# A change to a kernel

A Trainium2 kernel in Tile for eight cores. Each change is traced through the code before it is run; then its result is given, and at the end why.

## The inputs

From the reference program:

~~~python
D_MODEL = 1024
BATCH = 1
SEQ = 1024
DEPTH = 1
CHUNK = 64
Q_BLOCK = 128
PLE_DIM = 256
GDN_HEADS = 4
GDN_DK = 128
GDN_DV = 128
GDN_CONV = 4
MLA_HEADS = 4
MLA_NOPE = 128
MLA_ROPE = 64
MLA_V = 128
MLA_Q_LORA = 384
MLA_KV_LORA = 256
ROPE_THETA = 10000.0
D_FF = 2816
FFN_CONV = 3
ALPHA = (2.0 * DEPTH) ** 0.25
BETA = (8.0 * DEPTH) ** -0.25
NORM_EPS = 1e-6
GDN_QK = GDN_HEADS * GDN_DK
GDN_VW = GDN_HEADS * GDN_DV
D_IN = 2 * GDN_QK + 2 * GDN_VW + 2 * GDN_HEADS + MLA_Q_LORA + MLA_KV_LORA + MLA_ROPE
D_MIX = GDN_VW + MLA_HEADS * MLA_V
kernel_name = "hybrid_gdn_mla_convffn_deepnorm"
_drawn_inputs = setup_float32
def setup_float32(seed: int = 0) -> dict:
    key = jax.random.key(0)
    ks = jax.random.split(key, 24)
    f32 = jnp.float32
    L = DEPTH
    def nrm(k, shape, scale):
        return jax.random.normal(k, shape, f32) * scale
    dt = jnp.exp(jax.random.uniform(ks[5], (L, GDN_HEADS), f32, math.log(1e-3), math.log(1e-1)))
    return {
        "x": nrm(ks[0], (BATCH, SEQ, D_MODEL), 1.0),
        "p": nrm(ks[1], (L, BATCH, SEQ, PLE_DIM), 1.0),
        "w_in": nrm(ks[2], (L, D_MODEL, D_IN), D_MODEL ** -0.5),
        "gdn_conv_w": nrm(ks[3], (L, GDN_CONV, 2 * GDN_QK + GDN_VW), GDN_CONV ** -0.5),
        "gdn_a_log": jnp.log(jax.random.uniform(ks[4], (L, GDN_HEADS), f32, 1.0, 16.0)),
        "gdn_dt_bias": dt + jnp.log(-jnp.expm1(-dt)),
        "gdn_norm_g": 1.0 + nrm(ks[6], (L, GDN_DV), 0.02),
        "mla_q_norm_g": 1.0 + nrm(ks[7], (L, MLA_Q_LORA), 0.02),
        "mla_w_q_up": nrm(ks[8], (L, MLA_Q_LORA, MLA_HEADS * (MLA_NOPE + MLA_ROPE)), MLA_Q_LORA ** -0.5),
        "mla_kv_norm_g": 1.0 + nrm(ks[9], (L, MLA_KV_LORA), 0.02),
        "mla_w_kv_up": nrm(ks[10], (L, MLA_KV_LORA, MLA_HEADS * (MLA_NOPE + MLA_V)), MLA_KV_LORA ** -0.5),
        "w_out": nrm(ks[11], (L, D_MIX, D_MODEL), BETA * D_MIX ** -0.5),
        "ln1_g": 1.0 + nrm(ks[12], (L, D_MODEL), 0.02),
        "ln1_b": nrm(ks[13], (L, D_MODEL), 0.02),
        "ffn_w_up": nrm(ks[14], (L, D_MODEL, 2 * D_FF), D_MODEL ** -0.5),
        "ffn_conv_w": nrm(ks[15], (L, FFN_CONV, 2 * D_FF), FFN_CONV ** -0.5),
        "ffn_conv_b": nrm(ks[16], (L, 2 * D_FF), 0.01),
        "ffn_w_down": nrm(ks[17], (L, D_FF, D_MODEL), BETA * D_FF ** -0.5),
        "ple_w_gate": nrm(ks[18], (L, D_MODEL, D_MODEL), D_MODEL ** -0.5),
        "ple_b_gate": nrm(ks[19], (L, D_MODEL), 0.01),
        "ple_w_proj": nrm(ks[20], (L, PLE_DIM, D_MODEL), BETA * PLE_DIM ** -0.5),
        "ln2_g": 1.0 + nrm(ks[21], (L, D_MODEL), 0.02),
        "ln2_b": nrm(ks[22], (L, D_MODEL), 0.02),
    }
def setup_float32(seed=0):
    import zlib
    import numpy as np
    out = dict(_drawn_inputs(seed))
    spreads = {}
    factors = {'gdn_a_log': 2.87,
     'gdn_norm_g': 39.16,
     'mla_q_norm_g': 8.0,
     'mla_kv_norm_g': 8.0,
     'ln1_g': 2.844,
     'ln1_b': 2.722,
     'ffn_conv_b': 8.0,
     'ple_b_gate': 200.0,
     'ln2_g': 20.707,
     'ln2_b': 21.331}
    for name, (base, spread) in spreads.items():
        noise = np.random.default_rng([zlib.crc32(name.encode()), seed]).standard_normal(out[name].shape)
        drawn = base * np.exp(spread * noise) if base else spread * noise
        out[name] = __import__('jax').numpy.asarray(drawn.astype(out[name].dtype))
    for name, factor in factors.items():
        out[name] = (out[name] * factor).astype(out[name].dtype)
    return out
def setup_inputs():
    return {k: jnp.asarray(v).astype(jnp.bfloat16) for k, v in setup_float32(0).items()}
~~~

## The kernel

This version passes the check below. Parts that the changes do not touch are left out, as marked.

~~~python
import ml_dtypes
import numpy as np
import concourse.bass as bass
from concourse import mybir
from concourse.libnrt import PhysicalAddress, get_dma_mask_from_physical, logical_to_physical_core_id
F32 = mybir.dt.float32
BF = mybir.dt.bfloat16
ALU = mybir.AluOpType
ACT = mybir.ActivationFunctionType
AX = mybir.AxisListType
RG = [list(range(8))]
ALPHA = 2.0**0.25
EPS = 1e-6
# ... lines 14 to 21 left out
def _tables():
# ... lines 23 to 29 left out
    mats.append((blk(8) & (s < t)) * 1.0)
    for n in (8, 16, 32, 64):
        mats.append((blk(2 * n) & (t // n % 2 == 0) & (s // n % 2 == 1)) * -1.0)
    constb = _bf(np.concatenate(mats, 1))
    inv = 10000.0 ** (-np.arange(0, 64, 2, dtype=np.float64) / 64)
    ang = np.arange(1024)[:, None] * inv[None, :]
    cos, sin = np.cos(ang), np.sin(ang)
# ... lines 37 to 43 stand in the diff
        for r in range(2):
            mk[c, r] = np.where(key_chunk <= 2 * c + r, 0.0, -BIG)
    ind = np.zeros((2, 4, 128))
    ind[0, :, :64] = 1
    ind[1, :, 64:] = 1
    sel = np.zeros((8, 128, 9))
# ... lines 50 to 56 left out
        self.pool, self.at, self.end = pool, base, end
    def tile(self, shape, dtype, name, bufs=1):
        n = 4 if dtype == F32 else 2
        for d in shape[1:]:
            n *= d
        n = (n + 31) // 32 * 32
        off = self.at
        self.at += n * bufs
        assert self.at <= self.end, (name, self.at, self.end)
        return self.pool.tile(shape, dtype, name=name, offset=off, bufs=bufs), off
def kernel(tc, ins, outs):
    nc = tc.nc
    V, S, G, T = nc.vector, nc.scalar, nc.gpsimd, nc.tensor
    ins = {k: v[tuple(slice(None) for _ in v.shape)] for k, v in ins.items()}
    I = {k: v[0] for k, v in ins.items()}
    pid = nc.sync.partition_id()
    constb_h, ropet_h, ropef_h, mk_h, ind_h, sel_h = [nc.inline_tensor(a, name=f"tbl{i}") for i, a in enumerate(_tables())]
# ... lines 74 to 77 left out
    def mm(out, l, r, start, stop, **kw):
        return T.matmul(out, l, r, start=start, stop=stop, **kw)
    def bc(ap, axis, n):
        a = ap.unsqueeze(axis)
        sh = list(a.shape)
        sh[axis] = n
        return a.to_broadcast(sh)
    nosync = mybir.DependencyInfo(mybir.DependencyClass.NoSync, mybir.DependencyReason.DATA)
    def after(inst, prev):
        tc.add_manual_dep(inst.ins, prev.ins.name, nosync, reason="activation table order")
        return inst
    def last_send():
        return next(i.name for i in reversed(nc.cur_bb.bb.instructions) if type(i).__name__.startswith("InstRemoteDMABroadcast"))
    flat = lambda t: t[:].rearrange("p a b -> p (a b)")
    bulk = []
    def ld(dst, src, behind=None):
        i = nc.sync.dma_start(out=dst, in_=src)
        if behind is not None:
            tc.add_manual_dep(i.ins, behind, sync_dep, reason="leave the queue to the exchange")
        if len(bulk) >= 3:
            tc.add_manual_dep(i.ins, bulk[-3], sync_dep, reason="keep the queue short ahead of the exchanges")
        bulk.append(i.ins.name)
    with tc.sbuf_pool(name="sb", bufs=1) as pool, tc.psum_pool(name="psA", bufs=4) as psA, tc.psum_pool(
        name="psB", bufs=1
    ) as psB:
        def bankA():
            return psA.tile([128, 512], F32, name="bankA")
        def bankB():
            return psB.tile([128, 512], F32, name="bankB", bufs=4, offset=0)
# ... lines 107 to 115 left out
        RA = _Region(pool, oA, oB)
        A = lambda shape, dt, name: RA.tile(shape, dt, name)[0]
        x_t = A([128, 1024], BF, "x_t")
        cb = A([128, 9, 128], BF, "cb")
        sel = A([128, 9], F32, "sel")
        colsE = A([128, 48], F32, "colsE")
        colsF = A([128, 22], F32, "colsF")
        colsL = A([128, 176], F32, "colsL")
        bgate = A([1, 1024], BF, "bgate")
        pp = A([128, 1024], BF, "pp")
# ... lines 126 to 133 stand in the diff
        WUP = [128, 8, 2, 256]
        w_out = at([128, 8, 1024], BF, "w_out", oB)
        w_pg = at([128, 8, 1024], BF, "w_pg", oB + 16 * KB)
        wup, wdn = [None] * 11, [None] * 11
        for j in range(2):
            wup[j] = at(WUP, BF, f"wup{j}", oC + j * 8 * KB)
        w_k = at([128, 8, 512], BF, "w_k", oD)
        w_ab = at([128, 8, 704], BF, "w_ab", oD + 8192)
        w_v = at([128, 8, 512], BF, "w_v", oD + 19584)
        w_q = at([128, 8, 512], BF, "w_q", oD + 27776)
        w_z = at([128, 8, 512], BF, "w_z", oD + 35968)
        def load_wup(j, off=None, behind=None):
            if off is not None:
                wup[j] = at(WUP, BF, f"wup{j}", off)
            for g in range(2):
                c0 = g * 2816 + j * 256
                ld(wup[j][:, :, g, :], I["ffn_w_up"][:, c0 : c0 + 256].rearrange("(k p) n -> p k n", p=128), behind)
        def load_wdn(j, behind=None):
            wdn[j] = at([128, 2, 1024], BF, f"wdn{j}", oE + (j + (j > 4)) * 4 * KB)
            ld(wdn[j][:], I["ffn_w_down"][j * 256 : (j + 1) * 256, :].rearrange("(k p) n -> p k n", p=128), behind)
        eG1, eG2, eM, eC = oE, oE + 31 * KB, oE + 54 * KB, oE + 86 * KB
        R1, R2, RM, RC = (
# ... lines 156 to 160 left out
        G1 = lambda shape, dt, name, bufs=1: R1.tile(shape, dt, name, bufs)[0]
        G2 = lambda shape, dt, name, bufs=1: R2.tile(shape, dt, name, bufs)[0]
        M = lambda shape, dt, name, bufs=1: RM.tile(shape, dt, name, bufs)[0]
        C = lambda shape, dt, name, bufs=1: RC.tile(shape, dt, name, bufs)[0]
        Q4 = [128, 4, 128]
# ... lines 166 to 172 stand in the diff
        pT = C([128, 12, 131], BF, "pT")
        xT = C([128, 8, 131], BF, "xT")
        halo, oHalo = RM.tile([3, 1024], BF, "halo")
        def load_win(tl, a, b, t0=0):
            ld(tl[:, :, t0 : t0 + b - a], I["w_in"][:, a:b].rearrange("(k p) n -> p k n", p=128))
        rowsE = M([48, 128], BF, "rowsE")
        rowsF = M([22, 128], BF, "rowsF")
# ... lines 180 to 183 left out
        qr = M([66, 4, 128], BF, "qr")
# ... lines 185 to 198 left out
        load_win(w_q, 0, 512)
        G.dma_start(out=ad[:, 0, :], in_=ins["gdn_a_log"].to_broadcast([128, 4]))
        G.dma_start(out=ad[:, 1, :], in_=ins["gdn_dt_bias"].to_broadcast([128, 4]))
        G.dma_start(out=rowsF[0:3, :], in_=ins["mla_q_norm_g"].rearrange("o (c f) -> (o c) f", f=128))
        G.dma_start(out=rowsF[3:5, :], in_=ins["mla_kv_norm_g"].rearrange("o (c f) -> (o c) f", f=128))
        G.dma_start(out=rowsF[5:6, :], in_=ins["gdn_norm_g"])
        G.dma_start(out=rowsF[6:14, :], in_=ins["ln1_g"].rearrange("o (c f) -> (o c) f", f=128))
# ... lines 206 to 217 stand in the diff
        def load_w_out(h, behind=None):
            ld(w_out[:, 4 * h : 4 * h + 4, :], I["w_out"][512 * h : 512 * h + 512, :].rearrange("(k p) n -> p k n", p=128), behind)
        def load_w_pg(h, behind=None):
            ld(w_pg[:, 4 * h : 4 * h + 4, :], I["ple_w_gate"][512 * h : 512 * h + 512, :].rearrange("(k p) n -> p k n", p=128), behind)
# ... lines 222 to 256 left out
        f512 = lambda name: pool.tile([128, 512], F32, name=name, tag="f512", offset=oF, bufs=3)
        oF = eG1 + 25 * KB
        def proj(base, wt, bank, grp, st):
            if grp[0] == 0:
                st["ps"] = bank()
            elif grp[0] == 3:
                st["ps"] = bank()
            ps = st["ps"]
            for d in grp:
                n = d % 3
                for k in range(8):
                    mm(ps[:, n * 131 : (n + 1) * 131], wt[:, k, d * 128 : (d + 1) * 128], xT[:, k, :], k == 0, k == 7)
            if grp[-1] == 2:
                V.tensor_copy(pT[:, base : base + 3, :].rearrange("p a b -> p (a b)"), ps[:, 0:393])
            if grp[-1] == 3:
                S.copy(pT[:, base + 3, :], ps[:, 0:131])
        def conv(base, bank, grp, st):
            if grp[0] == 0:
                st["cv"] = bank()
            cv = st["cv"]
# ... lines 277 to 288 stand in the diff
        for k in range(8):
            mm(ps_ab[:, 0:8], xT[:, k, 3:131], w_b8[:, k, :], k == 0, k == 7)
        ab = G1([128, 8], F32, "ab")
        V.tensor_tensor(ab[:, 0:4], ps_ab[:, 0:4], ad[:, 1, :], ALU.add)
# ... lines 293 to 303 left out
        sb = G1([128, 4], F32, "sb")
# ... lines 305 to 329 left out
        i_set6 = after(S.preload_act_table_set("natural_log_exp_and_others"), i_silu)
# ... lines 331 to 346 left out
        V.tensor_tensor(ksb[:], ps_sb[:], flat(kT), ALU.mult)
        kp = G2(Q4, BF, "kp")
        V.tensor_tensor(flat(kp), ksb[:], rk[:], ALU.mult)
        Eq = G2(Q4, BF, "Eq")
        for h in range(4):
            after(S.activation(Eq[:, h, :], ps_rq[:, h * 128 : (h + 1) * 128], ACT.Exp, bias=ngc[:, h : h + 1]), i_set6)
        ex = G2([128, 12], F32, "ex")
# ... lines 354 to 360 stand in the diff
            T.transpose(tbe[:, h, :], Eq[:, h, :], ident)
        El8 = G1(Q4, BF, "El8")
        V.tensor_tensor(El8[:], tbe[:, 0:4, :], bc(cb[:, 4, :], 1, 4), ALU.mult)
        proj(8, w_v, bankB, (3,), sv)
        kvs = M([128, 640], BF, "kvs")
        G.memset(kvs[:, 512:640], 0.0)
        st = M([128, 8], F32, "st")
        kvf = M([128, 320], F32, "kvf")
# ... lines 369 to 375 stand in the diff
            if a == 0:
                pst[nm] = bankB()
            for k in range(a, b):
                mm(pst[nm][:, 0 : c1 - c0], xT[:, k, 3:131], w_ab[:, k, c0:c1], k == 0, k == 7)
        def f_kv():
            f_lat("kv", 6, 8, 384, 704)
# ... lines 382 to 389 stand in the diff
            G.tensor_tensor(rt[:, 1, :], kvf[:, 288:320], sin_, ALU.mult)
            G.tensor_tensor(rt[:, 2, :], kvf[:, 256:288], sin_, ALU.mult)
            G.tensor_tensor(rt[:, 3, :], kvf[:, 288:320], cos_, ALU.mult)
            G.tensor_tensor(kr[:, 0:32], rt[:, 0, :], rt[:, 1, :], ALU.subtract)
            G.tensor_tensor(kr[:, 32:64], rt[:, 2, :], rt[:, 3, :], ALU.add)
# ... lines 395 to 412 left out
        rhsu, oRhsu = R2.tile([128, 4, 256], BF, "rhsu")
        kdq = G2([128, 4, 256], BF, "kdq")
        vT = G2(Q4, BF, "vT")
        qT = G2(Q4, BF, "qT")
        base = G2([128, 4, 256], BF, "base")
        egr, oEgr = R2.tile(Q4, BF, "egr")
        qsq = G2(Q4, BF, "qsq")
        rq = G2([128, 4], F32, "rq")
        ptT = M([128, 2, 128], BF, "ptT")
        def f_tbk():
# ... lines 423 to 427 left out
        def f_r0():
            ps_r0 = bankA()
            for h in range(4):
                o = ps_r0[:, h * 128 : (h + 1) * 128]
                mm(o, gB[:, 0, h, :], Uinc, True, False)
                mm(o, gB[:, 1, h, :], Uinc, False, True)
            S.activation(flat(egr), ps_r0[:], ACT.Exp)
        G.tensor_tensor(base[:, :, 0:128], bc(ident, 1, 4), bc(ex[:, 4:8], 2, 128), ALU.mult)
        def f_tbv():
# ... lines 437 to 443 stand in the diff
                mm(ps_qk[:, h * 128 : (h + 1) * 128], kp[:, h, :], qT[:, h, :], True, True)
            V.tensor_tensor(kdq[:, :, 128:256], ps_qk[:].rearrange("p (a b) -> p a b", b=128), Eq[:], ALU.mult)
        def f_qn():
# ... lines 447 to 471 stand in the diff
            V.tensor_tensor(cqT[:], tbq[:, 0:3, :], bc(colsF[:, 0:3], 2, 128), ALU.mult)
        def f_wkT():
            tbw = tbankB()
            for h in range(4):
                for l in range(2):
                    T.transpose(tbw[:, h * 2 + l, :], w_kv[:, l, h * 256 : h * 256 + 128], ident)
            S.copy(wkT[:], tbw[:])
        def f_qnope():
            ps = bankB()
            for h in range(4):
                for k in range(3):
                    mm(ps[:, h * 128 : (h + 1) * 128], w_qu[:, k, h * 192 : h * 192 + 128], cqT[:, k, :], k == 0, k == 2)
# ... lines 484 to 497 stand in the diff
                mm(ps[:, h * 128 : (h + 1) * 128], wkT[:, h * 2 + l, :], qn[:, h, :], True, True)
            S.activation(qa[:, l].rearrange("p a b -> p (a b)"), ps[:], ACT.Copy, scale=colsF[:, 3 + l : 4 + l])
        ps_zt = {}
        def f_z(a, b):
            if a == 0:
                ps_zt["z"] = bankA()
            for k in range(a, b):
                mm(ps_zt["z"][:], xT[:, k, 3:131], w_z[:, k, :], k == 0, k == 7)
        def f_pp(n):
            if n == 0:
                tb = tbankA()
                for k in range(2):
                    T.transpose(tb[:, k, :], p_t[:, k * 128 : (k + 1) * 128], ident)
                V.tensor_copy(ptT[:], tb[:, 0:2, :])
                return
            ps = bankA()
            for k in range(2):
                mm(ps[:], ptT[:, k, :], w_pp[:, k, (n - 1) * 512 : n * 512], k == 0, k == 1)
            S.copy(pp[:, (n - 1) * 512 : n * 512], ps[:])
# ... lines 517 to 523 stand in the diff
            f_qk()
        fills = [
            (960, lambda: f_lat("kv", 0, 3, 384, 704)),
            (960, lambda: f_lat("kv", 3, 6, 384, 704)),
# ... lines 528 to 553 stand in the diff
            while fills and owed[0] >= fills[0][0] // 2:
                c, fn = fills.pop(0)
                owed[0] -= c
                fn()
            if not fills:
                owed[0] = 0
        P2 = [128, 2, 128]
        fillt(1900)
        ps_g = [bankA(), bankA()]
        for h in range(4):
# ... lines 564 to 569 stand in the diff
        oY = R1.at
        R1.at += 2 * 4 * 512
        oNN = R1.at
        R1.at += 2 * 2 * 1024 + 2 * 512
        assert R1.at <= oF, (R1.at - eG1)
# ... lines 575 to 611 left out
        for p in range(2):
            ps = bankA()
            for d in range(2):
                mm(rg(ps, 0, d), NN[p][:, 1, d, :], NN[p][:, 0, d, :], True, True)
# ... lines 616 to 622 stand in the diff
                mm(ps[:, d * 128 : (d + 1) * 128], W2[p][:, 1, d, :], W2[p][:, 0, d, :], True, True)
# ... lines 624 to 633 stand in the diff
        def blk1(ap, n, odd):
            return ap.rearrange("p (m e n) -> p m e n", e=2, n=n)[:, :, odd, :]
        for l in range(4):
            n = 8 << l
            pair = lambda t: t.rearrange("p (h m n) -> p h m n", h=2, n=n)
            for p in range(2):
                ps = bankA()
# ... lines 641 to 647 stand in the diff
                    X = XX[p][:, kind]
                    o = ps[:, kind * 128 : kind * 128 + 128]
                    if p:
                        mm(o, ident, blocks(X, n, kind), True, False)
# ... lines 652 to 657 left out
                for kind in ((0, 1) if l < 3 else (1,)):
                    X = blocks(XX[p][:, kind], n, kind)
                    o = pair(ps[:, kind * 128 : kind * 128 + 128])
                    if p == 0:
# ... lines 662 to 668 stand in the diff
        uu = G2(Q4, BF, "uu")
        gz = G2(Q4, BF, "gz")
        for p in range(2):
            ps = bankA()
# ... lines 673 to 693 left out
        AB, oAB = R2.tile([128, 8, 192], BF, "AB")
        with tc.collective(replica_groups=RG, shared_outs=[AB[:]], sems=1) as c2:
            (r2,) = c2.sems
            c2.remote_dma_broadcast_einops(AB[:], snd[:], remote_sem=r2, rearrange="R p S f -> S p R f")
            t2 = last_send()
            c2.wait_inc(r2, 16, acquire=[AB[:]])
# ... lines 700 to 718 stand in the diff
            mm(ps[:, 0:64], AB[:, n, 0:128], Sall[:, n, :], True, True)
            return lambda: V.tensor_tensor(Sall[:, n + 1, :], ps[:, 0:64], AB[:, n, 128:192], ALU.add)
        def scores(h):
            sc = xsc[h] = psB.tile([128, 1024], F32, name=f"sc{h % 2}", offset=(h % 2) * 4096)
            for n in range(2):
                o = sc[:, n * 512 : (n + 1) * 512]
                for l in range(2):
                    mm(o, qa[:, l, h, :], KV[:, n * 4 : n * 4 + 4, 256 + l * 128 : 384 + l * 128], l == 0, False)
                mm(o, qr[:, h, :], KR[:, n * 512 : (n + 1) * 512], False, True)
# ... lines 728 to 730 left out
        def sexp(h):
            S.activation(Ps[h], xsc[h][:], ACT.Exp, bias=mx[:, h, 1:2], scale=SC, accum_out=mx[:, h, 2:3])
        def snorm(h):
            V.reciprocal(mx[:, h, 3:4], mx[:, h, 2:3])
            V.tensor_scalar(Ps[h], Ps[h], mx[:, h, 3:4], None, ALU.mult)
        def trans(h):
            tb = xtr[h] = tbankA()
            for r in range(8):
                T.transpose(tb[:, r, :], Ps[h][:, r * 128 : (r + 1) * 128], ident)
        def tcopy(h, eng):
            eng(PT[:, h], xtr[h][:])
        def olat(h):
            ps = xol[h] = bankA()
            for l in range(2):
                for r in range(8):
                    mm(ps[:, l * 128 : (l + 1) * 128], KV[:, r, l * 128 : (l + 1) * 128], PT[:, h, r, :], r == 0, r == 7)
        def oscale(h):
            V.tensor_tensor(
                ol[:, h], xol[h][:, 0:256].rearrange("p (a b) -> p a b", b=128), bc(colsF[:, 3:5], 2, 128), ALU.mult
            )
        def wvup(h):
            ps = bankA()
            for l in range(2):
                mm(ps[:, 0:128], w_kv[:, l, h * 256 + 128 : h * 256 + 256], ol[:, h, l, :], l == 0, l == 1)
            S.copy(catT[:, 4 + h, :], ps[:, 0:128])
        V.tensor_copy(KR[0:64, :].rearrange("p (r f) -> p r f", f=128), KV[0:64, :, 512:640])
# ... lines 757 to 787 stand in the diff
            t3 = last_send()
# ... lines 789 to 825 stand in the diff
            load_wdn(j)
        ps_o = bankA()
        for h in range(4):
            mm(ps_o[:, h * 128 : (h + 1) * 128], kdq[:, h, 128:256], uu[:, h, :], h == 0, False, skip_group_check=True)
        for h in range(4):
            mm(
                ps_o[:, h * 128 : (h + 1) * 128],
                CTt[:, h, :],
                Sin[:, 2 * h : 2 * h + 2, :].rearrange("p a b -> p (a b)"),
                False,
# ... lines 836 to 876 stand in the diff
        mid.__exit__(None, None, None)
        lnbc = at([128, 2, 1024], BF, "lnbc", oE + 20 * KB)
        for n, nm in ((0, "g"), (1, "b")):
            nc.sync.dma_start(out=lnbc[:, n, :], in_=ins["ln1_" + nm].to_broadcast([128, 1024]))
        load_wup(4, oD + 27776)
        load_wdn(2)
        RL = _Region(pool, oE + 48 * KB, eC)
        L = lambda shape, dt, name, bufs=1: RL.tile(shape, dt, name, bufs)[0]
# ... lines 885 to 891 stand in the diff
            V.bn_stats(bs[:, n, :], y1[:, sl])
        f_pp(0)
        f_pp(1)
        f_pp(2)
        warm = bankA()
        for _ in range(5):
# ... lines 898 to 905 stand in the diff
            V.tensor_scalar(xh[:, sl], y1[:, sl], mv[:, 0:1], mv[:, 3:4], ALU.subtract, ALU.mult)
        hW = L([128, 8, 130], BF, "hW")
        tbs = [tbankA(), tbankA()]
        for k in range(8):
            T.transpose(tbs[k // 4][:, k % 4, :], xh[:, k * 128 : (k + 1) * 128], ident)
        for k in (0, 4, 1, 5, 2, 6, 3, 7):
            src = tbs[k // 4][:, k % 4, :]
            if k < 4:
# ... lines 914 to 920 stand in the diff
        with tc.collective(replica_groups=RG, shared_outs=[hr[:]], sems=1) as c4:
            (r4,) = c4.sems
# ... lines 923 to 929 stand in the diff
        load_wup(6, oD + 8192)
        load_wdn(6)
        load_wup(7, eC)
# ... lines 933 to 941 stand in the diff
        hh = L([128, 1024], F32, "hh")
        base2 = hh
        th_ = L([128, 1024], F32, "th_")
        i_hh = G.tensor_tensor(hh[:], xh[:], lnbc[:, 0, :], ALU.mult)
        tc.add_manual_dep(i_hh.ins, t4, nosync, reason="the halo goes first")
        G.tensor_tensor(hh[:], hh[:], lnbc[:, 1, :], ALU.add)
        for n in range(2):
            sl = slice(n * 512, (n + 1) * 512)
            ps = bankA()
# ... lines 951 to 963 stand in the diff
        RL.at = oSg + 768
        def cw(tap, tl):
# ... lines 966 to 976 left out
        for q_, i in enumerate(order):
            ps = bankA()
            us = [pool.tile([128, 128], F32, name=f"u{g_}", bufs=3, offset=oU + g_ * 1536) for g_ in range(2)]
            ubs = [pool.tile([128, 128], BF, name=f"ub{g_}", bufs=3, offset=oUb + g_ * 768) for g_ in range(2)]
# ... lines 981 to 989 left out
            for g_ in range(2):
                tl = g_ * 22 + i
                o = ps[:, g_ * 130 : (g_ + 1) * 130]
                S.activation(us[g_][:], o[:, 2:130], ACT.Identity, scale=cw(2, tl), bias=cbias(tl))
# ... lines 994 to 1000 stand in the diff
                if q_ < 7:
                    down(q_ - 3, 512, 1024)
            if q_ in (5, 8):
                n = (q_ - 5) // 3
                sl = slice(n * 512, (n + 1) * 512)
                after(G.tensor_scalar(th_[:, sl], th_[:, sl], 0.5, 0.5, ALU.mult, ALU.add), i_at)
                G.tensor_tensor(th_[:, sl], th_[:, sl], pp[:, sl], ALU.mult)
            if q_ in (12, 14):
                n = (q_ - 12) // 2
                sl = slice(n * 512, (n + 1) * 512)
# ... lines 1011 to 1022 left out
        y2 = at([128, 1024], F32, "y2", oY1)
        bs2 = L([128, 4, 6], F32, "bs2")
        V.tensor_tensor(y2[:, 0:512], pd[0][:], base2[:, 0:512], ALU.add)
        for n in range(4):
            sl = slice(n * 256, (n + 1) * 256)
            if n > 1:
                V.tensor_tensor(y2[:, sl], pd[1][:, (n - 2) * 256 : (n - 1) * 256], base2[:, sl], ALU.add)
# ... lines 1030 to 1036 stand in the diff
        for n in range(4):
            sl = slice(n * 256, (n + 1) * 256)
            V.scalar_tensor_tensor(y2[:, sl], y2[:, sl], mv[:, 0:1], lnbc2[:, 0, sl], ALU.subtract, ALU.mult)
            V.scalar_tensor_tensor(fins[n][:], y2[:, sl], mv[:, 3:4], lnbc2[:, 1, sl], ALU.mult, ALU.add)
        with tc.collective(replica_groups=RG, shared_outs=[e[:] for e in evs], sems=4) as c5:
            for arm in tc.SwitchCoreId([mybir.EngineType.Pool, mybir.EngineType.SP], n=256):
# ... lines 1043 to 1046 left out
                for n in range(4):
                    c5.remote_dma(
# ... lines 1049 to 1051 left out
                        pid=to.pnc,
# ... lines 1053 to 1059 left out
~~~

## The check

Each version is built for the chip and then run in the instruction-level simulator with its race detector on. The run must end, and the outputs must be finite and agree with the reference within bounds. A version can fail by a data race, a semaphore race, a deadlock, NaN or inf, wrong values, a read of memory that it has not written, or a refusal by the build. The simulator fills memory that was never written with NaN and refuses most reads of bytes that still belong to an earlier tile. Tile gives a tile its slot at its first write; tiles of one tag take their slots in the order in which the code first writes them, while other ready work may be reordered; a deadlock over slots is found when the kernel is built.

## Change 1, to the kernel above

~~~diff
--- before.py
+++ after.py
@@ -37,7 +37,7 @@
     ropet = np.concatenate([cos, sin], 1).astype(np.float32)
     ct = np.concatenate([cos, cos], 1).T.reshape(64, 8, 128).transpose(1, 0, 2)
     st = np.concatenate([-sin, sin], 1).T.reshape(64, 8, 128).transpose(1, 0, 2)
-    ropef = np.stack([ct, st], 2).reshape(8 * 64, 2 * 128).astype(np.float32)
+    ropef = np.concatenate([ct, st], 1).reshape(8 * 128, 128).astype(np.float32)
     key_chunk = np.arange(1024) // 64
     mk = np.zeros((8, 2, 1024))
     for c in range(8):
@@ -126,8 +126,8 @@
         catT = A([128, 8, 128], BF, "catT")
         ones = A([128, 128], BF, "ones")
         eps_c = A([128, 1], F32, "eps_c")
-        mhalf = A([128, 1], F32, "mhalf")
-        hl128 = A([128, 1], F32, "hl128")
+        mhalf = A([128, 4], F32, "mhalf")
+        fold = A([128, 64], BF, "fold")
         ident = cb[:, 0, :]
         Uinc = cb[:, 1, :]
         at = lambda shape, dt, name, off: pool.tile(shape, dt, name=name, offset=off)
@@ -166,7 +166,6 @@
         V.memset(ones[:], 1.0)
         V.memset(eps_c[:], EPS)
         V.memset(mhalf[:], -0.5)
-        V.memset(hl128[:], float(-0.5 * np.log(128.0)))
         i_set6a = S.preload_act_table_set("natural_log_exp_and_others")
         diag_, oDiag = RC.tile([128, 6144], BF, "diag")
         diag = diag_[:].rearrange("p (i j c) -> p i j c", j=4, c=128)
@@ -206,12 +205,12 @@
         G.dma_start(out=rowsF[14:22, :], in_=ins["ln1_b"].rearrange("o (c f) -> (o c) f", f=128))
         w_qu = M([128, 3, 768], BF, "w_qu")
         w_kv = M([128, 2, 1024], BF, "w_kv")
-        p_t = M([128, 256], BF, "p_t")
+        p_t = G2([128, 256], BF, "p_t")
         w_pp, oPP = RM.tile([128, 2, 1024], BF, "w_pp")
-        ropef = M([64, 2, 128], F32, "ropef")
+        ropef = M([128, 128], F32, "ropef")
         ld(w_qu[:], I["mla_w_q_up"].rearrange("(k p) n -> p k n", p=128))
         ld(w_kv[:], I["mla_w_kv_up"].rearrange("(k p) n -> p k n", p=128))
-        nc.sync.dma_start(out=ropef[:], in_=ropef_h[bass.ds(pid * 64, 64), :].rearrange("p (a b) -> p a b", b=128))
+        nc.sync.dma_start(out=ropef[:], in_=ropef_h[bass.ds(pid * 128, 128), :])
         load_win(w_z, 1536, 2048)
         nc.sync.dma_start(out=p_t[:], in_=I["p"][0])
         ld(w_pp[:], I["ple_w_proj"].rearrange("(k p) n -> p k n", p=128))
@@ -277,12 +276,10 @@
             for d in grp:
                 for j in range(4):
                     mm(cv[:, d * 128 : (d + 1) * 128], diag[:, base + d, j, :], pT[:, base + d, j : j + 128], j == 0, j == 3)
-        def silu_into(dst, src):
-            e1, l1 = f512("e1"), f512("l1")
-            S.activation(e1[:], src, ACT.Exp, scale=-1.0)
-            S.activation(l1[:], e1[:], ACT.Ln, bias=1.0)
-            S.activation(e1[:], l1[:], ACT.Exp, scale=-1.0)
-            V.tensor_tensor(dst, src, e1[:], ALU.mult)
+        def silu2_into(dst, src):
+            t = f512("t")
+            after(S.activation(t[:], src, ACT.Tanh, scale=0.5), i_set0)
+            V.scalar_tensor_tensor(dst, t[:], 1.0, src, ALU.add, ALU.mult)
         kT = G1(Q4, BF, "kT")
         sk, sv, sq_ = {}, {}, {}
         ps_ab = bankB()
@@ -354,7 +351,11 @@
         kdl = G1([128, 4], F32, "kdl")
         V.tensor_tensor(kdl[:], cc[:, 4:8], cc[:, 0:4], ALU.subtract)
         after(S.activation(ex[:, 0:8], cc[:], ACT.Exp), i_set6)
-        after(S.activation(ex[:, 8:12], kdl[:], ACT.Exp), i_set6)
+        i_ex = after(S.activation(ex[:, 8:12], kdl[:], ACT.Exp), i_set6)
+        i_set0 = after(S.preload_act_table_set("exp_and_others"), i_ex)
+        sbh = G2([128, 4], F32, "sbh")
+        V.tensor_scalar(sbh[:], sb[:], 0.5, None, ALU.mult)
+        V.tensor_tensor(fold[:], ident[:, 0:64], ident[:, 64:128], ALU.add)
         proj(8, w_v, bankB, (1, 2), sv)
         tbe = tbankA()
         for h in range(4):
@@ -369,7 +370,7 @@
         junk = M([128, 384], BF, "junk")
         rt = M([128, 4, 32], F32, "rt")
         kr = M([128, 64], BF, "kr")
-        abq = M([128, 384], F32, "abq")
+        abq, oAbq = RM.tile([128, 384], F32, "abq")
         KV = at([128, 8, 640], BF, "KV", oD + 8192)
         pst = {}
         def f_lat(nm, a, b, c0, c1):
@@ -382,8 +383,8 @@
             ps_kv = pst["kv"]
             V.tensor_copy(kvf[:, 256:320], ps_kv[:, 256:320])
             S.activation(junk[:, 0:256], ps_kv[:, 0:256], ACT.Square, accum_out=st[:, 0:1])
-            S.activation(st[:, 1:2], st[:, 0:1], ACT.Ln, scale=1.0 / 256, bias=eps_c[:])
-            S.activation(st[:, 2:3], st[:, 1:2], ACT.Exp, scale=-0.5)
+            G.tensor_scalar(st[:, 1:2], st[:, 0:1], 1.0 / 256, EPS, ALU.mult, ALU.add)
+            G.tensor_tensor(st[:, 2:3], st[:, 1:2], mhalf[:, 0:1], ALU.pow)
             V.tensor_scalar(kvs[:, 0:256], ps_kv[:, 0:256], st[:, 2:3], None, ALU.mult)
             cos_, sin_ = ropet[:, 0:32], ropet[:, 32:64]
             G.tensor_tensor(rt[:, 0, :], kvf[:, 256:288], cos_, ALU.mult)
@@ -437,7 +438,7 @@
             tbv = tbankB()
             for h in range(4):
                 T.transpose(tbv[:, h, :], vT[:, h, :], ident)
-            V.tensor_tensor(rhsu[:, :, 128:256], tbv[:, 0:4, :], bc(sb[:], 2, 128), ALU.mult)
+            V.tensor_tensor(rhsu[:, :, 128:256], tbv[:, 0:4, :], bc(sbh[:], 2, 128), ALU.mult)
         def f_qk():
             ps_qk = bankA()
             for h in range(4):
@@ -447,25 +448,26 @@
             ps_qn = bankA()
             for h in range(4):
                 mm(ps_qn[:, h : h + 1], qsq[:, h, :], ones[:, 0:1], True, True)
-            S.activation(rq[:], ps_qn[:, 0:4], ACT.Ln, bias=eps_c[:])
-            S.activation(rq[:], rq[:], ACT.Exp, scale=-0.5, bias=hl128[:])
+            V.tensor_scalar(rq[:], ps_qn[:, 0:4], 4.0 * EPS, 128.0, ALU.add, ALU.mult)
+            G.tensor_tensor(rq[:], rq[:], mhalf[:], ALU.pow)
         cqh, oCqh = RM.tile([128, 384], BF, "cqh")
         cqT = M([128, 3, 128], BF, "cqT")
-        wqs = M([128, 3, 4, 64], BF, "wqs")
+        wqs = M([128, 3, 4, 128], BF, "wqs")
         wkT = at([128, 8, 128], BF, "wkT", oHalo)
         qn = A(Q4, BF, "qn")
-        rr = [None, None]
+        rr = at(Q4, BF, "rr", oAbq)
         qa, oQA = RM.tile([128, 2, 4, 128], BF, "qa")
         mq = {}
         def f_cqT():
             S.activation(junk[:, 0:384], abq[:], ACT.Square, accum_out=st[:, 3:4])
-            S.activation(st[:, 4:5], st[:, 3:4], ACT.Ln, scale=1.0 / 384, bias=eps_c[:])
-            S.activation(st[:, 5:6], st[:, 4:5], ACT.Exp, scale=-0.5)
+            G.tensor_scalar(st[:, 4:5], st[:, 3:4], 1.0 / 384, EPS, ALU.mult, ALU.add)
+            G.tensor_tensor(st[:, 5:6], st[:, 4:5], mhalf[:, 0:1], ALU.pow)
             V.tensor_scalar(cqh[:], abq[:], st[:, 5:6], None, ALU.mult)
             wv = w_qu[:].rearrange("p k (h f) -> p k h f", f=192)
             for k in range(3):
-                G.tensor_copy(wqs[:, k, :, 0:32], wv[:, k, :, 160:192])
-                G.tensor_copy(wqs[:, k, :, 32:64], wv[:, k, :, 128:160])
+                G.tensor_copy(wqs[:, k, :, 0:64], wv[:, k, :, 128:192])
+                G.tensor_copy(wqs[:, k, :, 64:96], wv[:, k, :, 160:192])
+                G.tensor_copy(wqs[:, k, :, 96:128], wv[:, k, :, 128:160])
             tbq = tbankB()
             for k in range(3):
                 T.transpose(tbq[:, k, :], cqh[:, k * 128 : (k + 1) * 128], ident)
@@ -484,14 +486,14 @@
             S.copy(flat(qn), ps[:])
         def f_qrope(i):
             ps = bankA()
-            for h in range(4):
-                for k in range(3):
-                    l = w_qu[:, k, h * 192 + 128 : h * 192 + 192] if i == 0 else wqs[:, k, h, :]
-                    mm(ps[0:64, h * 128 : (h + 1) * 128], l, cqT[:, k, :], k == 0, k == 2)
-            rr[i] = f512(f"rr{i}")[0:64, :].rearrange("p (a b) -> p a b", b=128)
-            V.tensor_tensor(rr[i], ps[0:64, :].rearrange("p (a b) -> p a b", b=128), bc(ropef[:, i, :], 1, 4), ALU.mult)
-            if i == 1:
-                V.tensor_tensor(qr[0:64], rr[0], rr[1], ALU.add)
+            if i == 0:
+                for h in range(4):
+                    for k in range(3):
+                        mm(ps[:, h * 128 : (h + 1) * 128], wqs[:, k, h, :], cqT[:, k, :], k == 0, k == 2)
+                V.tensor_tensor(rr[:], ps[:].rearrange("p (a b) -> p a b", b=128), bc(ropef[:], 1, 4), ALU.mult)
+            else:
+                mm(ps[0:64, :], fold[:], flat(rr), True, True)
+                S.copy(qr[0:64].rearrange("p a b -> p (a b)"), ps[0:64, :])
         def f_qa(l):
             ps = bankA()
             for h in range(4):
@@ -517,7 +519,7 @@
         def f_conv(base, g, st_, dst=None, bank=bankB):
             conv(base, bank, g, st_)
             if dst is not None:
-                silu_into(flat(dst), st_["cv"][:])
+                silu2_into(flat(dst), st_["cv"][:])
         def f_qdone():
             V.tensor_tensor(base[:, :, 128:256], qT[:], egr[:], ALU.mult)
             S.activation(flat(qsq), flat(qT), ACT.Square)
@@ -528,26 +530,36 @@
             (640, f_kv),
             (1024, lambda: f_conv(8, (0, 1), sv)),
             (1024, lambda: f_conv(8, (2, 3), sv, vT)),
-            (1048, lambda: proj(0, w_q, bankB, (0,), sq_)),
-            (1048, lambda: proj(0, w_q, bankB, (1,), sq_)),
-            (1048, lambda: proj(0, w_q, bankB, (2,), sq_)),
-            (1048, lambda: proj(0, w_q, bankB, (3,), sq_)),
             (1152, lambda: f_lat("cq", 0, 3, 0, 384)),
             (1152, lambda: f_lat("cq", 3, 6, 0, 384)),
             (800, f_cq),
+            (512, f_tbk),
             (384, f_tbl),
-            (512, f_tbk),
-            (1024, lambda: f_conv(0, (0, 1), sq_)),
-            (1024, lambda: f_conv(0, (2, 3), sq_, qT)),
+            (384, f_cqT),
             (512, f_tbv),
-            (384, f_cqT),
             (1024, f_wkT),
             (1536, f_qnope),
             (1536, lambda: f_qrope(0)),
-            (1536, lambda: f_qrope(1)),
-            (512, lambda: f_qa(0)),
-            (512, lambda: f_qa(1)),
+            (1024, lambda: f_qa(0)),
+            (512, lambda: f_qrope(1)),
+            (1024, lambda: f_qa(1)),
+            (1048, lambda: proj(0, w_q, bankA, (0,), sq_)),
+            (1048, lambda: proj(0, w_q, bankA, (1,), sq_)),
+            (1048, lambda: proj(0, w_q, bankA, (2,), sq_)),
+            (1048, lambda: proj(0, w_q, bankA, (3,), sq_)),
+            (1024, lambda: f_conv(0, (0, 1), sq_, None, bankA)),
+            (1024, lambda: f_conv(0, (2, 3), sq_, qT, bankA)),
+            (1024, f_r0),
+            (1024, lambda: f_z(0, 2)),
+            (1024, lambda: f_z(2, 4)),
+            (1024, lambda: f_z(4, 6)),
+            (1024, lambda: f_z(6, 8)),
         ]
+        early = len(fills) - 18
+        def piece(n=1):
+            for _ in range(n):
+                if fills:
+                    fills.pop(0)[1]()
         owed = [0]
         def fillt(cols):
             owed[0] += cols
@@ -564,6 +576,7 @@
             mm(ps_g[h // 2][:, (h % 2) * 128 : (h % 2 + 1) * 128], kp[:, h, :], kp[:, h, :], True, True)
         fillt(1000)
         GT = G1(Q4, BF, "GT")
+        oCT = R1.at
         CT = [G1(Q4, BF, f"CT{l}") for l in range(4)]
         oXX = R1.at
         R1.at += 2 * 2 * 1024
@@ -616,7 +629,7 @@
                 mm(rg(ps, 1, d), NN[p][:, 0, d, :], NN[p][:, 1, d, :], True, True)
             W2[p] = at([128, 2, 2, 128], BF, f"W2{p}", oNN + 2048 + p * 1024)
             cp(p, f4(W2[p]), ps[:])
-            fillt(1200)
+            fillt(900)
         for p in range(2):
             ps = bankA()
             for d in range(2):
@@ -624,10 +637,10 @@
             W4[p] = at(P2, BF, f"W4{p}", oNN + 4096 + p * 512)
             cp(p, flat(W4[p]), ps[:, 0:256])
             XX[p] = apply(p, XX[p], lambda d: W2[p][:, 0, d, :])
-        fillt(1200)
+        fillt(900)
         for p in range(2):
             XX[p] = apply(p, XX[p], lambda d: W4[p][:, d, :])
-        fillt(1200)
+        fillt(900)
         def blocks(ap, n, odd):
             v = ap.rearrange("p h (m e n) -> p h m e n", e=2, n=n)
             return v[:, :, :, odd, :]
@@ -641,7 +654,7 @@
                 for d in range(2):
                     mm(ps[:, d * 64 : (d + 1) * 64], CT[l][:, 2 * p + d, :], blk1(XX[p][:, 0, d, :], n, 0), True, True)
                 cp(p, blocks(Y[p][l][:], n, 0), pair(ps[:, 0:128]))
-            fillt(800)
+            fillt(600)
             for p in range(2):
                 ps = bankA()
                 for kind in ((0, 1) if l < 3 else (1,)):
@@ -662,7 +675,7 @@
                         V.tensor_tensor(X, o, X, ALU.add)
                     else:
                         S.copy(X, o)
-            fillt(1200)
+            fillt(900)
         while any(fn is f_tbv for _, fn in fills):
             fills.pop(0)[1]()
         wn = G2(Q4, BF, "wn")
@@ -700,19 +713,15 @@
         load_w_out(1, t2)
         load_w_pg(0, t2)
         load_w_pg(1, t2)
-        load_wup(0, None, t2)
-        while fills:
-            fills.pop(0)[1]()
+        while len(fills) > early:
+            piece()
         mid = tc.manual_schedule(engines={mybir.EngineType.DVE, mybir.EngineType.Activation})
         mid.__enter__()
         Sall = G2([128, 8, 64], BF, "Sall")
         Sin = G2([128, 8, 64], BF, "Sin")
-        PTP = at([128, 6144], BF, "PTP", oDiag)
-        PT = PTP[:, 0:4096].rearrange("p (b a c) -> p b a c", a=8, c=128)
+        PT = at([128, 4, 8, 128], BF, "PT", oXX)
         mx = M([128, 4, 4], F32, "mx")
-        Ps = [PTP[:, 4096:5120], PTP[:, 5120:6144]]
-        for n, o in ((2, oRhsu), (3, oAB)):
-            Ps.append(at([128, 1024], BF, f"P{n}", o)[:] if n == 2 else None)
+        Ps = [at([128, 1024], BF, f"P{n}", o)[:] for n, o in ((0, oCT), (1, oCT + 2048), (2, oRhsu))] + [None]
         xsc, xtr, xol = {}, {}, {}
         def scan(n):
             ps = bankA()
@@ -757,31 +766,27 @@
         G.memset(Sall[:, 0, :], 0.0)
         V.tensor_copy(Sall[:, 1, :], AB[:, 0, 128:192])
         scores(0)
-        add = scan(1)
         smax(0)
-        add()
-        f_z(0, 3)
-        add = scan(2)
+        scores(1)
         sexp(0)
-        add()
-        scores(1)
-        add = scan(3)
-        add()
         smax(1)
-        f_r0()
+        V.tensor_copy(Sall[:, 1, :], AB[:, 0, 128:192])
         snorm(0)
-        add = scan(4)
-        add()
-        sexp(1)
-        trans(0)
-        f_z(3, 6)
-        add = scan(5)
-        add()
-        tcopy(0, S.copy)
-        snorm(1)
-        scores(2)
-        add = scan(6)
-        add()
+        for n in range(1, 7):
+            add = scan(n)
+            if n == 1:
+                sexp(1)
+            if n == 3:
+                trans(0)
+            elif n == 5:
+                trans(1)
+            else:
+                piece()
+            add()
+            if n == 2:
+                snorm(1)
+            if n == 3:
+                tcopy(0, S.copy)
         with tc.collective(replica_groups=RG, shared_outs=[Sin[:]], sems=1) as c3:
             (r3,) = c3.sems
             c3.remote_dma_broadcast_einops(Sin[:], Sall[:], remote_sem=r3, rearrange="R p S f -> S p R f")
@@ -789,37 +794,42 @@
             c3.wait_inc(r3, 16, acquire=[Sin[:]])
         Ps[3] = at([128, 1024], BF, "P3", oAB)[:]
         ol = at([128, 4, 2, 128], BF, "ol", oCqh)
-        trans(1)
-        V.tensor_tensor(base[:, :, 128:256], qT[:], egr[:], ALU.mult)
+        scores(2)
+        tcopy(1, V.tensor_copy)
+        olat(0)
         smax(2)
-        S.activation(flat(qsq), flat(qT), ACT.Square)
+        piece(2)
         sexp(2)
-        f_z(6, 8)
-        olat(0)
-        tcopy(1, V.tensor_copy)
-        f_qk()
         scores(3)
         oscale(0)
-        ez, lz = f512("ez"), f512("lz")
-        S.activation(ez[:], ps_zt["z"][:], ACT.Exp, scale=-1.0)
+        piece(2)
         smax(3)
-        S.activation(lz[:], ez[:], ACT.Ln, bias=1.0)
+        snorm(2)
+        olat(1)
+        sexp(3)
+        piece(2)
+        oscale(1)
+        while fills:
+            piece()
+        trans(2)
+        V.tensor_tensor(base[:, :, 128:256], qT[:], egr[:], ALU.mult)
+        snorm(3)
+        tcopy(2, V.tensor_copy)
+        S.activation(flat(qsq), flat(qT), ACT.Square)
+        silu2_into(flat(gz), ps_zt["z"][:])
+        f_qk()
+        trans(3)
         f_qn()
-        sexp(3)
-        olat(1)
-        snorm(2)
-        S.activation(ez[:], lz[:], ACT.Exp, scale=-1.0)
         psc = bankA()
         for h in range(4):
             o = psc[:, h * 128 : (h + 1) * 128]
             mm(o, ident, base[:, h, 128:256], True, False)
             mm(o, wn[:, h, :], kdq[:, h, 128:256], False, True)
         S.copy(flat(CTt), psc[:])
-        oscale(1)
-        V.tensor_tensor(flat(gz), ps_zt["z"][:], ez[:], ALU.mult)
-        trans(2)
-        snorm(3)
-        load_wup(1, None, t3)
+        wvup(0)
+        olat(2)
+        load_wup(0, None, t3)
+        load_wup(1)
         load_wup(2, oD)
         load_wup(3, oD + 19584)
         for j in range(2):
@@ -836,41 +846,37 @@
                 h == 3,
                 skip_group_check=True,
             )
-        tcopy(2, V.tensor_copy)
+        tcopy(3, V.tensor_copy)
         osq = f512("osq")
         S.activation(osq[:], ps_o[:], ACT.Square)
-        trans(3)
-        wvup(0)
+        oscale(2)
+        wvup(1)
+        olat(3)
         so = G2([128, 4, 4], F32, "so")
         V.tensor_tensor(so[:, 1, :], rq[:], rq[:], ALU.mult)
         V.tensor_reduce(so[:, 0, :], osq[:].rearrange("p (a b) -> p a b", b=128), AX.X, ALU.add)
         V.tensor_tensor(so[:, 0, :], so[:, 0, :], so[:, 1, :], ALU.mult)
-        S.activation(so[:, 1, :], so[:, 0, :], ACT.Ln, scale=1.0 / 128, bias=eps_c[:])
-        S.activation(so[:, 2, :], so[:, 1, :], ACT.Exp, scale=-0.5)
-        tcopy(3, S.copy)
-        olat(2)
-        wvup(1)
-        V.tensor_tensor(so[:, 3, :], so[:, 2, :], rq[:], ALU.mult)
+        V.tensor_scalar(so[:, 1, :], so[:, 0, :], 1.0 / 128, EPS, ALU.mult, ALU.add)
+        G.tensor_tensor(so[:, 2, :], so[:, 1, :], mhalf[:], ALU.pow)
+        wvup(2)
+        oscale(3)
+        V.scalar_tensor_tensor(so[:, 3, :], so[:, 2, :], 0.5, rq[:], ALU.mult, ALU.mult)
         og = G2(Q4, BF, "og")
         for h in range(4):
             V.scalar_tensor_tensor(
                 og[:, h, :], ps_o[:, h * 128 : (h + 1) * 128], so[:, 3, h : h + 1], gz[:, h, :], ALU.mult, ALU.mult
             )
-        oscale(2)
-        olat(3)
+        wvup(3)
         tbo = tbankA()
         for h in range(4):
             T.transpose(tbo[:, h, :], og[:, h, :], ident)
-        oscale(3)
         V.tensor_scalar(catT[:, 0:4, :], tbo[:, 0:4, :], colsF[:, 5:6], None, ALU.mult)
         pm = [bankA(), bankA()]
         def mix(ks):
             for n in range(2):
                 for k in ks:
-                    mm(pm[n][:], catT[:, k, :], w_out[:, k, n * 512 : (n + 1) * 512], k == 0, k == 7, skip_group_check=True)
-        wvup(2)
-        mix(range(0, 6))
-        wvup(3)
+                    mm(pm[n][:], catT[:, k, :], w_out[:, k, n * 512 : (n + 1) * 512], k == 4, k == 3, skip_group_check=True)
+        mix(range(4, 8))
         tb = tbankB()
         for n in range(2):
             T.transpose(tb[:, n, 0:88], rowsL[:, n, :], cb[0:88, 0, 0:88])
@@ -885,7 +891,7 @@
         y1, oY1 = RL.tile([128, 1024], F32, "y1")
         bs = L([128, 2, 6], F32, "bs")
         mv = L([128, 4], F32, "mv")
-        mix((6, 7))
+        mix(range(0, 4))
         for n in range(2):
             sl = slice(n * 512, (n + 1) * 512)
             V.scalar_tensor_tensor(y1[:, sl], x_t[:, sl], ALPHA, pm[n][:], ALU.mult, ALU.add)
@@ -898,8 +904,8 @@
             mm(warm[:], ident, w_out[:, 0, 0:512], True, True)
         V.tensor_copy(colsL[:].rearrange("p (a b) -> p a b", b=88), tb[:, 0:2, 0:88])
         V.bn_aggr(mv[:, 0:2], bs[:].rearrange("p a b -> p (a b)"))
-        S.activation(mv[:, 2:3], mv[:, 1:2], ACT.Ln, bias=eps_c[:])
-        S.activation(mv[:, 3:4], mv[:, 2:3], ACT.Exp, scale=-0.5)
+        G.tensor_tensor(mv[:, 2:3], mv[:, 1:2], eps_c[:], ALU.add)
+        G.tensor_tensor(mv[:, 3:4], mv[:, 2:3], mhalf[:, 0:1], ALU.pow)
         xh = L([128, 1024], BF, "xh")
         for n in range(2):
             sl = slice(n * 512, (n + 1) * 512)
@@ -914,7 +920,6 @@
                 V.tensor_scalar(hW[:, k, 2:130], src, colsF[:, 6 + k : 7 + k], colsF[:, 14 + k : 15 + k], ALU.mult, ALU.add)
             else:
                 i_ln1 = S.activation(hW[:, k, 2:130], src, ACT.Identity, scale=colsF[:, 6 + k : 7 + k], bias=colsF[:, 14 + k : 15 + k])
-        i_set18b = after(S.preload_act_table_set("silu_and_others"), i_ln1)
         hs = L([128, 8, 2], BF, "hs")
         V.tensor_copy(hs[:], hW[:, :, 128:130])
         hr = L([128, 8, 16], BF, "hr")
@@ -923,7 +928,10 @@
             c4.remote_dma_broadcast_einops(hr[:], hs[:].rearrange("p a b -> p (a b)"), remote_sem=r4, repeat="R p f -> S p R f")
             t4 = last_send()
             c4.wait_inc(r4, 16, acquire=[hr[:]])
-        load_wdn(3, t4)
+        lnbc2 = L([128, 2, 1024], BF, "lnbc2")
+        hm = L([128, 8, 16], F32, "hm")
+        i_hm = V.tensor_tensor(hm[:], hr[:], bc(sel[:, 0:8], 2, 16), ALU.mult)
+        load_wdn(3, i_hm.ins.name)
         load_wdn(4)
         load_wup(5, oD + 35968)
         load_wdn(5)
@@ -933,9 +941,6 @@
         load_wdn(7)
         load_wup(8, eC + 8 * KB)
         load_wdn(8)
-        lnbc2 = L([128, 2, 1024], BF, "lnbc2")
-        hm = L([128, 8, 16], F32, "hm")
-        V.tensor_tensor(hm[:], hr[:], bc(sel[:, 0:8], 2, 16), ALU.mult)
         hx = L([128, 16], F32, "hx")
         V.tensor_reduce(hx[:], hm[:].rearrange("p r f -> p f r"), AX.X, ALU.add)
         i_halo = V.tensor_copy(hW[:, :, 0:2], hx[:].rearrange("p (a b) -> p a b", b=2))
@@ -951,13 +956,14 @@
             for k in range(8):
                 mm(ps[:], hW[:, k, 2:130], w_pg[:, k, sl], k == 0, False)
             mm(ps[:], ones[0:1, :], bgate[:, sl], False, True)
-            after(S.activation(th_[:, sl], ps[:], ACT.Tanh, scale=0.5), i_set18b)
+            i_th = S.activation(th_[:, sl], ps[:], ACT.Tanh, scale=0.5)
         load_wup(9, oB)
         load_wup(10, oB + 8 * KB)
         load_wdn(9)
         load_wdn(10)
         for n, nm in ((0, "g"), (1, "b")):
-            nc.sync.dma_start(out=lnbc2[:, n, :], in_=ins["ln2_" + nm].to_broadcast([128, 1024]))
+            ld(lnbc2[:, n, :], ins["ln2_" + nm].to_broadcast([128, 1024]))
+        i_set18b = after(S.preload_act_table_set("silu_and_others"), i_th)
         aT = L([128, 22, 128], BF, "aT")
         pd = [bankB(), bankB()]
         oU, oUb, oSg = RL.at, RL.at + 3072, RL.at + 3072 + 1536
@@ -994,7 +1000,7 @@
                 V.scalar_tensor_tensor(us[g_][:], o[:, 1:129], cw(1, tl), us[g_][:], ALU.mult, ALU.add)
                 i_ub = V.scalar_tensor_tensor(ubs[g_][:], o[:, 0:128], cw(0, tl), us[g_][:], ALU.mult, ALU.add)
             sg = pool.tile([128, 128], BF, name="sg", bufs=3, offset=oSg)
-            i_sl = S.activation(sg[:], ubs[0][:], ACT.Silu)
+            after(S.activation(sg[:], ubs[0][:], ACT.Silu), i_set18b)
             i_at = G.tensor_tensor(aT[:, i, :], sg[:], ubs[1][:], ALU.mult)
             if q_ >= 3:
                 down(q_ - 3, 0, 512)
@@ -1030,7 +1036,7 @@
             V.bn_stats(bs2[:, n, :], y2[:, sl])
         V.bn_aggr(mv[:, 0:2], bs2[:].rearrange("p a b -> p (a b)"))
         G.tensor_tensor(mv[:, 2:3], mv[:, 1:2], eps_c[:], ALU.add)
-        G.tensor_tensor(mv[:, 3:4], mv[:, 2:3], mhalf[:], ALU.pow)
+        G.tensor_tensor(mv[:, 3:4], mv[:, 2:3], mhalf[:, 0:1], ALU.pow)
         orow = outs[0][0].rearrange("(r p) n -> p r n", p=128)
         evs = [at([128, 8, 256], BF, f"every{n}", oD + n * 4 * KB) for n in range(4)]
         fins = [L([128, 256], BF, f"fin{n}") for n in range(4)]
~~~

### Trace

1. Hunks, in order.
- `ropef` host table becomes [1024,128].
- `mhalf` widens to [128,4]; `fold` [128,64] replaces `hl128` and its memset.
- `p_t` moves from `M` to `G2`; the `ropef` tile and its load become [128,128].
- `silu2_into` replaces `silu_into`; `i_set0`, `sbh` and the `fold` write appear.
- `abq` keeps its offset; the KV, q-latent, `rq`, gated-norm and LN1 roots move to `ALU.pow`.
- `wqs` doubles, `rr` overlays `abq`, and `f_qrope` becomes one product plus a fold matmul.
- `fills` is reordered to 29 entries with `early` and `piece`; q work moves to `bankA`; `fillt` counts shrink.
- `PT` goes to `oXX`, P0 and P1 to `oCT`; the middle section is reordered.
- `mix` starts at k=4; `wup0` loads later; `load_wdn(3)` waits on `i_hm`; the Silu table preload moves behind Tanh.

2. Rope table. `ct` and `st` are each (8,64,128). Concatenation on axis 1 gives (8,128,128), hence 1024 rows, and core c reads rows 128c to 128c+127. Row j holds cos and row 64+j holds signed sin. The last core reads 896 to 1023, in bounds.

3. Does `wqs` match those rows? Columns 0:64 take 128:192, 64:96 take 160:192, and 96:128 take 128:160. PSUM partitions 64:128 thus hold the half-swapped vector, to be multiplied by (-sin, sin). `fold` is `ident[:, 0:64] + ident[:, 64:128]`, one at p=j and p=j+64, so `mm(ps[0:64, :], fold[:], flat(rr), True, True)` adds the halves. Output is 512 fp32, one bank. `bc(ropef[:], 1, 4)` is [128,4,128], matching `ps`. The products are now rounded to bf16 before the sum, a small error. Rows 64 and 65 of `qr` stay untouched.

4. Can `rr` overwrite live `abq`? `abq` is 384×4 = 1536 bytes and `rr` 4×128×2 = 1024. The last printed readers of `abq` are Square and the `cqh` product in `f_cqT`, entry 11; `rr` is first written in entry 15. It closes, because a slot is given at the first write.

5. Factors of two. `(tanh(x/2)+1)*x` is 2·silu(x). For v, `sbh` carries 0.5 into `rhsu`. For q, the sum of squares is 4s, so `(4s + 4*EPS)*128` to the power -0.5 is half the old `rq`. `ps_o` is doubled through `base` and `kdq`; `so[:,0]` gets 4 × 1/4 = 1. Then `so[:,3]` is 0.5 × rq/2, `ps_o` gives 2 and `gz` gives 2: the product is 1. The k activation stands in lines left out and no hunk alters it.

6. Engines for the roots. Every `G.` operand (`st`, `rq`, `so`, `mv`, `mhalf`, `eps_c`) is SBUF; the Trainium skill says GpSimd cannot reach PSUM. The one PSUM source, `ps_qn[:, 0:4]`, is read by `V.tensor_scalar`. `silu2_into` has one PSUM input. The [128,4] `mhalf` matches `rq` and `so`; the [128,1] uses take `mhalf[:, 0:1]`.

7. Fill count. KV 3, v conv 2, cq 3, then `f_tbk, f_tbl, f_cqT, f_tbv, f_wkT, f_qnope, f_qrope0, f_qa0, f_qrope1, f_qa1` = 18. Four q projections, two convs, `f_r0` and four z pieces make 11. Total 29, so `early` = 11. The scan loop pops at n=1,2,4,6: the four projections. Then `piece(2)` takes both convs, the next takes `f_r0` and z(0,2), the next z(2,4) and z(4,6), and `while fills` takes z(6,8). All come before `base` reads `qT` and `egr`. If `fillt` pops further, items only run sooner.

8. Are the delayed q inputs still there? `diag`, `pT`, `xT` and `w_q` are now read inside the middle section. `PT` left `oDiag`, which removes the overlay there. `load_wup(4, oD + 27776)` over `w_q` and `load_wup(7, eC)` come after the section. `w_z` is overlaid by `wup5`, also later. No printed load takes them early.

9. New homes. `CT` is 4×1024 bytes, so P0 and P1 at 2048 each fill it exactly; `CT[l]` is last read in the level loop, before `sexp(0)`. `PT` is 8192 bytes, exactly the 4096 of XX plus 4096 of Y. XX is consumed before the scan. P0 and P1 are last read by `trans(0)` and `trans(1)`, before `load_wdn`. Could `wdn1` at oE+4..8 KiB meet `PT`? If so, its DMA waits for `olat(3)`, which needs no later load; no cycle.

10. PSUM slots. `sc0` and `sc1` take all four psB banks, and q and z now use the four bankA slots. In the loop the q projection holds one, a scan one, a transpose one. At n=4 proj(2) ends with its V copy, freeing it ahead of `add()`. Could DVE order stall here? The matmuls of that copy read only `w_q` and `xT`; on PE they stand behind the one of `scan(4)`, which needs the `add()` of n=3, and that is ahead of the copy on DVE. Later z, xol1, tb2 and the next tile make at most four; `oscale(1)` and `tcopy(2)` free theirs before `f_qk` needs DVE. Around `ps_o`: tb3, xol2, ps_o, wv1 are four; xol3 follows `tcopy(3)` and `oscale(2)`. No slot waits on its own successor.

11. Manual ACT and DVE order. ACT: sexp0, sexp1, tcopy0, the q copy, conv tanh, sexp2, `f_r0` exp, sexp3. DVE: smax0, smax1, snorm0, add1, add2, snorm1, and on to add6, tcopy1, smax2. snorm0 follows sexp0; sexp1 follows smax1; smax2 needs `scores(2)`, whose sc0 was freed by sexp0. The kept `V.tensor_copy(Sall[:, 1, :], ...)` now appears twice: same value, same engine, before `scan(1)`; harmless. All seven states are written before `c3` sends `Sall`; P3 takes `oAB` after `scan(6)`.

12. `mix`: k order is 4..7, then 0..3; start at `k == 4`, stop at `k == 3`, each n in its own bank. The Trainium skill requires the flag that clears the written-bits on the group's first matmul; that holds. `catT[4..7]` is written by `wvup(0..3)` first.

13. Tail. `load_wdn(3, i_hm.ins.name)` waits for `hm`, which waits only for the halo already sent, so no cycle is seen. `lnbc2`, `hm`, `hx` keep their order in `L`. `i_set18b` is defined before the loop. `i_sl` loses its assignment; no printed line reads it. `p_t` is early in G2 (from oE+31 KiB); `wdn6` reaches it only after `f_pp(0)`.

14. Space. `M` grows by 1536 - 512 - 512 = 512 bytes, `G2` by 544, `A` by 128 - 32 = 96. The totals cannot be formed, as allocations are left out; an unseen assert is the main risk.

15. No printed line yields a fault. The riskiest new access is `PT` and P0/P1 over the solver's tiles, closed by XX and `CT` being consumed before `sexp(0)` and `tcopy(0, S.copy)`. The forecast is that the version passes, with space in `A`, `M` or `G2` as residual doubt.

Verdict before the run: it passes the check (chance of passing: 77 in 100).

### Result

The version passed the check.

## Why change 1 passed

A near version deadlocked:

~~~text
concourse.bass_interp.DeadlockException: Deadlock detected!
Tile PTP_880 (needed by I-902, InstActivation from kernel.py::743) is waiting for a slot of tag 'offset=194688 bytes=12288 bufs=1 align_bytes=32' of pool 'sb' (bufs=1); all of that tag's slots are held by diag_131.
Tile wdn0_1168 (needed by I-1169, InstDMACopy from kernel.py::94) is waiting for a slot of tag 'offset=106624 bytes=4096 bufs=1 align_bytes=32' of pool 'sb' (bufs=1); live tiles on the bytes of that tag's free slots: gB_352.
If the tiles on a line above must be live at the same time, raise bufs= for their tag or give some of them another tag.
[cut]
~~~

From that version to this one:

~~~diff
--- before.py
+++ after.py
@@ -577,4 +577,5 @@
         fillt(1000)
         GT = G1(Q4, BF, "GT")
+        oCT = R1.at
         CT = [G1(Q4, BF, f"CT{l}") for l in range(4)]
         oXX = R1.at
@@ -719,10 +720,7 @@
         Sall = G2([128, 8, 64], BF, "Sall")
         Sin = G2([128, 8, 64], BF, "Sin")
-        PTP = at([128, 6144], BF, "PTP", oDiag)
-        PT = PTP[:, 0:4096].rearrange("p (b a c) -> p b a c", a=8, c=128)
+        PT = at([128, 4, 8, 128], BF, "PT", oXX)
         mx = M([128, 4, 4], F32, "mx")
-        Ps = [PTP[:, 4096:5120], PTP[:, 5120:6144]]
-        for n, o in ((2, oRhsu), (3, oAB)):
-            Ps.append(at([128, 1024], BF, f"P{n}", o)[:] if n == 2 else None)
+        Ps = [at([128, 1024], BF, f"P{n}", o)[:] for n, o in ((0, oCT), (1, oCT + 2048), (2, oRhsu))] + [None]
         xsc, xtr, xol = {}, {}, {}
         def scan(n):
~~~

The easiest place to break is the home of the softmax tiles. The q convolutions now run inside the manually ordered section, after `sexp(0)`, and `conv` still reads `diag[:, base + d, j, :]`.

In the near version P0 lay in `PTP` at `oDiag`, 6144 × 2 = 12288 bytes, the size in the message, held by `diag_131`. The waiting activation I-902 comes from line 743, which by the hunk offsets is the one in `sexp`; `sexp(0)` is the first write of `PTP` in the fixed order. It waits for the release of `diag`, which needs the q convolutions. The second of them needs `pT[:, base + 3, :]`, filled by an `S.copy` queued on the same engine after `sexp(0)`: a cycle. The wait of `wdn0` on `gB_352` is likely a consequence, since `f_r0` reads `gB` and sits behind the convolutions.

The rule, from the message: a tile gets its slot only when the bytes' holder is released. Under a fixed engine order, no reader of the old tile may depend on a later instruction of that engine.

`oCT = R1.at`, the new `Ps` and `PT` at `oXX` put these tiles on `CT`, XX and Y, which the solver has finished with. P0 and P1 take 2048 + 2048 bytes of the 4096 of `CT`, and `PT` 8192 of 4096 + 4096. In the earlier passing kernel, `while fills` drained every convolution before `sexp(0)`.

On a chip. No chip run of this version is shown, and a pass in the simulator leaves that open.

The trace in hindsight. The forecast was right. Step 8 decided it: `diag` is read inside the middle section and "`PT` left `oDiag`, which removes the overlay there"; the near run confirms it. Step 9 supplied the new homes, with sizes that recount correctly.

The "All seven states" of step 11 holds for the slots that the vector engine writes: slot 1 by the copy, slots 2 to 7 by `scan(1)` to `scan(6)`. `Sall` has eight slots, and slot 0 is the zero from `G.memset`.

The pass settles the open doubt of step 14 on space. Step 5 on the k activation, step 9 on the last readers of XX and step 13 on where `p_t` lies in `G2` rested on left-out lines.

To carry over. When work is moved past the first write of a tile laid over its inputs, inside a fixed engine order, check that every reader of the old tile can finish without anything queued behind that write; otherwise move the overlay to bytes already dead, as here, or put that work back ahead of the write, as in the earlier passing kernel.
